# A change to a kernel

A Trainium2 kernel in raw Bass. Each change is traced through the code before it is run; then its result is given, and at the end why.

## The inputs

From the reference program:

~~~python
D_MODEL = 1024
BATCH = 1
SEQ = 512
DEPTH = 2
DEC_BATCH = 1
DEC_SEQ = 64
PAST_LEN = 256
CHUNK = 64
EPS = 1e-6
ROPE_THETA = 10000.0
D_FF = 2816
NEG = -1e30
MLP_CHUNK = 128
A_GROUPS = 4
A_GDIM = 64
A_WIDTH = A_GROUPS * A_GDIM
B_HEADS = 8
B_KV_HEADS = 2
B_HEAD_DIM = 64
B_GROUP = B_HEADS // B_KV_HEADS
B_Q = B_HEADS * B_HEAD_DIM
B_KV = B_KV_HEADS * B_HEAD_DIM
WINDOW = 128
C_HEADS = 4
C_Q_LORA = 384
C_KV_LORA = 128
C_NOPE = 64
C_ROPE = 32
C_V = 64
MLA_Q_BLOCK = 128
SPLIT_SIZES = (A_WIDTH, A_WIDTH, B_Q, B_KV, B_KV, C_Q_LORA, C_KV_LORA, C_ROPE)
D_IN = sum(SPLIT_SIZES)
D_MIX = A_WIDTH + B_Q + C_HEADS * C_V
kernel_name = "hymba_chunk_stream_encoder_step"
_drawn_inputs = setup_inputs
def setup_inputs(seed: int = 0) -> dict:
    key = jax.random.key(seed)
    ks = iter(jax.random.split(key, 32))
    def nrm(shape, scale):
        return jax.random.normal(next(ks), shape, jnp.float32) * scale
    def gain(shape):
        return 1.0 + nrm(shape, 0.02)
    swa_c = min(WINDOW, PAST_LEN)
    return {
        "x_prompt": nrm((BATCH, SEQ, D_MODEL), 1.0),
        "x_sample": nrm((DEC_BATCH, DEC_SEQ, D_MODEL), 1.0),
        "cache_swa_k": nrm((DEPTH, DEC_BATCH, swa_c, B_KV_HEADS, B_HEAD_DIM), 1.0),
        "cache_swa_v": nrm((DEPTH, DEC_BATCH, swa_c, B_KV_HEADS, B_HEAD_DIM), 1.0),
        "cache_mla_ckv": nrm((DEPTH, DEC_BATCH, PAST_LEN, C_KV_LORA), 1.0),
        "cache_mla_kpe": nrm((DEPTH, DEC_BATCH, PAST_LEN, C_ROPE), 1.0),
        "norm_ffn1": gain((DEPTH, D_MODEL)),
        "w1_gate": nrm((DEPTH, D_MODEL, D_FF), D_MODEL ** -0.5),
        "w1_up": nrm((DEPTH, D_MODEL, D_FF), D_MODEL ** -0.5),
        "w1_down": nrm((DEPTH, D_FF, D_MODEL), D_FF ** -0.5),
        "norm_mix": gain((DEPTH, D_MODEL)),
        "w_in": nrm((DEPTH, D_MODEL, D_IN), D_MODEL ** -0.5),
        "cm_w_s": nrm((DEPTH, A_GROUPS, MLP_CHUNK, MLP_CHUNK), MLP_CHUNK ** -0.5),
        "cm_b": 1.0 + nrm((DEPTH, A_GROUPS, MLP_CHUNK), 0.1),
        "swa_sink": nrm((DEPTH, B_HEADS), 0.5),
        "mla_norm_q": gain((DEPTH, C_Q_LORA)),
        "mla_w_uq": nrm((DEPTH, C_Q_LORA, C_HEADS * (C_NOPE + C_ROPE)), C_Q_LORA ** -0.5),
        "mla_w_uk": nrm((DEPTH, C_HEADS, C_KV_LORA, C_NOPE), C_KV_LORA ** -0.5),
        "mla_w_uv": nrm((DEPTH, C_HEADS, C_KV_LORA, C_V), C_KV_LORA ** -0.5),
        "mla_norm_kv": gain((DEPTH, C_KV_LORA)),
        "w_out": nrm((DEPTH, D_MIX, D_MODEL), D_MIX ** -0.5),
        "norm_ffn2": gain((DEPTH, D_MODEL)),
        "w2_gate": nrm((DEPTH, D_MODEL, D_FF), D_MODEL ** -0.5),
        "w2_up": nrm((DEPTH, D_MODEL, D_FF), D_MODEL ** -0.5),
        "w2_down": nrm((DEPTH, D_FF, D_MODEL), D_FF ** -0.5),
        "norm_final": gain((D_MODEL,)),
    }
def setup_inputs(seed=0):
    import zlib
    import numpy as np
    out = dict(_drawn_inputs(seed))
    spreads = {}
    factors = {'norm_ffn1': 4.591,
     'swa_sink': 64.0,
     'mla_norm_q': 8.0,
     'mla_norm_kv': 2.875,
     'norm_ffn2': 5.832,
     'norm_final': 7.832,
     'cache_swa_k': 4.142,
     'cache_swa_v': 3.46,
     'cache_mla_ckv': 6.667,
     'cache_mla_kpe': 8.0,
     'cm_b': 4.206}
    for name, (base, spread) in spreads.items():
        noise = np.random.default_rng([zlib.crc32(name.encode()), seed]).standard_normal(out[name].shape)
        drawn = base * np.exp(spread * noise) if base else spread * noise
        out[name] = __import__('jax').numpy.asarray(drawn.astype(out[name].dtype))
    for name, factor in factors.items():
        out[name] = (out[name] * factor).astype(out[name].dtype)
    return out
~~~

## The kernel

This version passes the check below. Parts that the changes do not touch are left out, as marked.

~~~python
from contextlib import ExitStack
import concourse.bass as bass
import numpy as np
from concourse import mybir
F32 = mybir.dt.float32
F32R = mybir.dt.float32r
ACT = mybir.ActivationFunctionType
ALU = mybir.AluOpType
AX_X = mybir.AxisListType.X
P = 128
D_MODEL, D_FF, DEPTH = 1024, 2816, 2
SEQ, DEC = 512, 64
NT = SEQ + DEC
HALF = NT // 2
THIRD_T = NT // 3
KD = D_MODEL // P
# ... lines 17 to 31 left out
TILES = [(t * P, min(P, NT - t * P)) for t in range(5)]
# ... lines 33 to 35 left out
DOWN_SLOTS = 2 * KD
F1D = 0
ZIN = F1D + DOWN_SLOTS
AB = ZIN + len(WIN)
CC = AB + 6
F2D = CC + 2
SLOTS = F2D + DOWN_SLOTS
KEY_SLOT = ZIN + WIN.index("kpe")
assert all(x % RING == 0 for x in (F1D, ZIN, AB, F2D, SLOTS))
MP = KF // 2
SETS = 2 * MP
KP = KD // 2
PHASE = 7 * SETS
A11, A12, S1, S2, S3, S4, A22 = range(7)
B11, B21, B22, T1, T2, T3, T4 = range(7)
ALONE, FIRST, SECOND, THIRD = range(4)
DOWN_ORDER = [16, 17, 18, 19] + list(range(7)) + [20, 21, 15]
DOWN_K = 7
NP = len(DOWN_ORDER)
BLOCK_K = 7
EVEN_K, ODD_K = slice(BLOCK_K, BLOCK_K + KD, 2), slice(BLOCK_K + 1, BLOCK_K + KD, 2)
DOWN_PAIR = [0, 1, 3, 2, 2, 2, 2, 3]
H_PARTS = 8
def down_first(n):
    return (15, 15, 0, 0)[n] if n < 4 else (0, 15)[n % 2]
def down_tile_of(n):
    return n % 2 if n < 4 else n // 2
def down_unit(g, j):
    return ((0 if g % 2 else 4) + j) % 8
def down_set(ph, g):
# ... lines 66 to 68 left out
PRODUCTS = {A11: (B11, ALONE, None), A12: (B21, FIRST, 0), S1: (T1, SECOND, 0), S2: (T2, FIRST, 1),
            S3: (T3, SECOND, 1), S4: (B22, THIRD, 0), A22: (T4, THIRD, 1)}
C11, C12, C21, C22, U2, U4, U3, P1 = range(8)
def squared(layer, w):
    return w == 0 or layer + 1 == DEPTH
# ... lines 74 to 97 left out
MLA_TILES = [1, 3, 4, 2, 0]
# ... lines 99 to 117 left out
    t0, nq = TILES[i]
    keys = [(-1, WINDOW), (4, DEC)] if i == 4 else ([(i - 1, P)] if i else []) + [(i, P)]
    return i, jj, t0, nq, keys
def mla_unit(n):
    i, pair = MLA_TILES[n // 2], n % 2
    t0, nq = TILES[i]
# ... lines 124 to 212 left out
        for engine, name in evacuated(prior):
# ... lines 214 to 247 left out
G_FFN1, G_MIX, G_FFN2, G_Q, G_KV = 0, 24, 40, 56, 62
N_GAINS = 64
def build(nc, a, outs):
    ctx = ExitStack()
    with ctx:
# ... lines 253 to 275 left out
        rms = sb("rms", [P, NT])
        sq_sum = sb("sq_sum", [P, NT])
        sq_tmp = sb("sq_tmp", [P, NT])
        ident = sb("ident", [P, P])
        root_tok = sb("root_tok", [P, 5])
        rot64 = sb("rot64", [P, P])
        rep32 = sb("rep32", [2 * C_ROPE, P])
        mean_d = sb("mean_d", [P, P])
        gains = sb("gains", [P, N_GAINS])
        eps = sb("eps", [P, 3])
# ... lines 286 to 320 left out
        down_acc = at("down_sums", [P, 5, HALF], F32, x0 + 4 * 2 * 3 * HALF * 4 + 4 * 2 * 2 * P * 4)
        y_in = at("y_in", [P, KD, NT], F32, x0)
# ... lines 323 to 385 left out
        ps = [ctx.enter_context(nc.psum_tensor(f"pair{p}", [P, 2, 512], F32)) for p in range(4)]
# ... lines 387 to 392 left out
        def sem(name):
            return ctx.enter_context(nc.semaphore(name))
        waits_passed = sem("waits_passed")
        raw_loaded = [sem(f"raw_loaded{r}") for r in range(RAW)]
        high_ready, low_ready, slot_used = sem("high_ready"), sem("low_ready"), sem("slot_used")
        key_high, key_low = sem("key_high"), sem("key_low")
        ident_in, consts_in, gain_rows_in = sem("ident_in"), sem("consts_in"), sem("gain_rows_in")
        x_in = [sem(f"x_in{f}") for f in range(4)]
        x_sample_in = sem("x_sample_in")
        const_made, gains_T, gains_ready = sem("const_made"), sem("gains_transposed"), sem("gains_ready")
        xT_done = sem("xT_done")
        h_ready, xh_ready, x_ready = sem("h_ready"), sem("xh_ready"), sem("x_ready")
        sq_made, sq_added = sem("sq_made"), sem("sq_added")
        sum_done, root_done, rms_ready = sem("sum_done"), sem("root_done"), sem("rms_ready")
        g_scaled, silu_done, prod_ready = sem("g_scaled"), sem("silu_done"), sem("prod_ready")
        set_in = [sem(f"set_in{b}") for b in range(2)]
        chunk_high, chunk_sum, chunk_used = sem("chunk_high"), sem("chunk_sum"), sem("chunk_used")
        low_by_dve, low_by_pool = sem("low_by_dve"), sem("low_by_pool")
        left_made, out_made = sem("left_made"), sem("out_made")
        b12_high, b12_ready = sem("b12_high"), sem("b12_ready")
        t_even, t_odd, t_sum = sem("t_even"), sem("t_odd"), sem("t_sum")
        t_high = [sem(f"t_high{n}") for n in range(4)]
        t_ready = [sem(f"t_ready{n}") for n in range(7)]
        fh_ready, f_ready = sem("hidden_high_ready"), sem("hidden_ready")
        c_part_done = sem("c_part_done")
        cleared = sem("sq_sum_cleared")
        pe_step, act_step, dve_step = sem("pe_step"), sem("act_step"), sem("dve_step")
        sign_made = sem("sign_made")
        mix_in, table_in, mix_stored = sem("mix_in"), sem("table_in"), sem("mix_stored")
        y_done, y_stored, y_scale = sem("y_done"), sem("y_stored"), sem("y_scale")
# ... lines 423 to 428 stand in the diff
        d_left, d_out, d_scaled, h_part = sem("down_left"), sem("down_out"), sem("down_scaled"), sem("h_part")
        dt_sum, dt_high, dt_ready = sem("down_t_sum"), sem("down_t_high"), sem("down_t_ready")
        h_by_act, plain_low = sem("h_by_act"), sem("plain_low")
        def stand_alone(eng):
            eng.sem_inc(waits_passed, 1)
        def slot_done(eng, layer, s, ahead=0):
            eng.wait_ge(slot_used, layer * SLOTS + ahead + (RING + s + 1))
        def pe_did(eng, layer, name):
            if name in SLOT_ENDS:
                slot_done(eng, layer, SLOT_ENDS[name])
# ... lines 439 to 444 left out
        def updates(layer, phase):
            return KD + layer * (3 * KD) + KD * phase
# ... lines 447 to 451 left out
        def _(sp):
            sp.dma_start(ident[:, :], a["const"][0]).then_inc(ident_in, 16)
            sp.dma_start(x_tok[0:DEC, 4, :], a["x_sample"][0]).then_inc(x_sample_in, 16)
# ... lines 455 to 459 left out
            sp.dma_start(mean_d[:, :], a["const"][3]).then_inc(consts_in, 16)
# ... lines 461 to 471 left out
            def gate_up(layer, w, w_up, w_gate):
# ... lines 473 to 477 left out
                sp.wait_ge(low_ready, layer * SLOTS + ((F1D, F2D)[w] + RAW))
                if w == 0:
                    if layer == 0:
                        sp.wait_ge(x_in[2], 16)
                    else:
                        sp.wait_ge(h_part, H_PARTS * (2 * layer))
# ... lines 484 to 489 left out
                else:
                    sp.wait_ge(h_ready, updates(layer, 1) + 1)
# ... lines 492 to 504 left out
            def down(layer, base_slot, w, phase):
                def plain(n):
                    k0, m = down_first(n), down_tile_of(n)
                    src = w[layer, k0 * P:(k0 + DOWN_K) * P, m * P:(m + 1) * P].rearrange("(k p) n -> p k n", p=P)
                    into(base_slot + n, layer, 0, [(tiles(base_slot + n, DOWN_K, 1), src)])
                def block_set(g):
                    d = down_set(phase, g)
                    if g == 0:
                        sp.wait_ge(prod_ready, (phase + 1) * KF)
                    else:
                        sp.wait_ge(d_low, 7 * d)
                    stand_alone(sp)
                    src = w[layer, BLOCK_K * P:(BLOCK_K + KD) * P, 2 * g * P:2 * (g + 1) * P].rearrange("(k p) n -> p k n", p=P)
                    sp.dma_start(down_raw[:, :, :, :].rearrange("p q e c -> p (q e) c"), src).then_inc(down_in, 16)
                for n in range(4):
                    plain(n)
                block_set(0)
                plain(4)
                plain(5)
                for g in range(4):
                    plain(2 * g + 6)
                    plain(2 * g + 7)
                    if g < 3:
                        block_set(g + 1)
                plain(14)
                plain(15)
            def w_in(layer, zs_):
                src = a["w_in"][layer].rearrange("(k p) n -> p k n", p=P)
                if zs_[0] == WIN[0]:
                    sp.wait_ge(h_part, H_PARTS * (2 * layer + 1))
# ... lines 535 to 641 left out
            for t, (t0, n) in enumerate(TILES):
                sp.wait_ge(y_left, t + 1)
# ... lines 644 to 649 left out
        def _(pool):
# ... lines 651 to 685 left out
            def ffn(layer, w, d):
# ... lines 687 to 691 left out
                pool.wait_ge(low_ready, layer * SLOTS + (d + RAW + DOWN_SLOTS))
# ... lines 693 to 698 left out
        def _(act):
# ... lines 700 to 711 left out
            def square(m, count):
                act.wait_ge(h_ready, count + (m + 1))
                nc.scalar.activation(squares[m][:, :], h[:, m, :], ACT.Square).then_inc(sq_made, 1)
            def square_in_turn(m, count, added):
                act.wait_ge(h_ready, count + (m + 1))
                act.wait_ge(sq_added, added + (m + 1))
                stand_alone(act)
                nc.scalar.activation(sq_tmp[:, :], h[:, m, :], ACT.Square).then_inc(sq_made, 1)
            def absorb(m, count, gain_col):
                act.wait_ge(h_ready, count + (m + 1))
                nc.scalar.activation(xh[:, m, :], h[:, m, :], ACT.Copy, scale=gain_at(gain_col + m)).then_inc(xh_ready, 1)
            def even(ph, p, count, gain_col):
                act.wait_ge(h_ready, count + (2 * p + 1))
# ... lines 725 to 730 left out
            def odd(ph, p, count, gain_col):
                act.wait_ge(h_ready, count + (2 * p + 2))
# ... lines 733 to 746 left out
            def root(count, sums):
                act.wait_ge(sum_done, 2 * count + 2)
                nc.scalar.activation(sq_tmp[0:96, 0:THIRD_T], sums, ACT.Sqrt, bias=eps[0:96, 0:1]).then_inc(root_done, 2)
            def keep_scale(ph, part, pair, half):
                act.wait_ge(scale_made, 2 * ph + part + 1)
                dst, src = (rms[:, 0:2 * THIRD_T], ps[pair][:, 0, 0:2 * THIRD_T]) if part == 0 else (rms[:, 2 * THIRD_T:NT], ps[pair][:, half, 0:THIRD_T])
                nc.scalar.activation(dst, src, ACT.Copy).then_inc(rms_spread, 1)
            def gate_up(layer, w, base_slot, slot_free):
# ... lines 755 to 760 left out
                def during(i, b):
                    q = set_number(layer, w, i, b)
                    opens = isinstance(i, int) and i == 0
                    last = isinstance(i, int) and i == MP - 1 and b == 1
# ... lines 765 to 838 left out
            def down(layer, w, base_slot, tail):
# ... lines 840 to 855 left out
                for g in range(4):
# ... lines 857 to 860 left out
                    if g in (1, 2):
                        act.wait_ge(h_ready, updates(layer, 2 * w) + 2 * g)
                    elif g == 3:
                        act.wait_ge(h_part, H_PARTS * ph + 6)
                    stand_alone(act)
                    nc.scalar.activation(down_acc[:, 4, :], ps[ALONE][:, 0, 0:HALF], ACT.Copy).then_inc(d_left, 1)
# ... lines 867 to 888 left out
                    slot_done(act, layer, base_slot + 2 * g + 6)
                    down_chunk(ph, g + 1, S3)
                    down_chunk(ph, g + 1, S4)
                    slot_done(act, layer, base_slot + 2 * g + 7)
                    down_chunk(ph, g + 1, A22)
            def down_square(layer, w, m):
                square_in_turn(m, updates(layer, 2 * w), 2 * KD * layer + KD * w)
            def down_to_mixing(layer):
                def tail():
                    for m in range(KD):
                        absorb(m, updates(layer, 0), layer * KD + G_MIX)
                        if m >= 4:
                            down_square(layer, 0, m)
                        if m in (5, 6):
                            high(layer, ZIN + m - 5)
                down(layer, 0, F1D, tail)
            def down_to_gate_up(layer):
                count, ph, gain_col = updates(layer, 2), 2 * layer + 2, layer * KD + (G_FFN1 + KD)
# ... lines 907 to 913 stand in the diff
                        if m == 5:
                            slot_done(act, layer, F2D + 14)
                    opening(ph, q, count, gain_col, room, lambda r: slot_done(act, layer, F2D + 12 + r))
                down(layer, 1, F2D, tail)
            def plain_chunks(q, b, n):
# ... lines 919 to 921 left out
            def opening(ph, q, count, gain_col, ahead, free):
                for p in range(KP):
                    act.wait_ge(h_ready, count + (2 * p + 1))
                    for half, (dst, signal) in enumerate(((tr[p // 2][:, seat(p), 0, B11, :], t_high[0]), (b12[:, p, 0, :], b12_high))):
                        nc.scalar.activation(dst, h[:, 2 * p, half * HALF:(half + 1) * HALF], ACT.Copy, scale=gain_at(gain_col + 2 * p)).then_inc(signal, 1)
                    ahead(2 * p)
                    act.wait_ge(h_ready, count + (2 * p + 2))
# ... lines 929 to 971 left out
            def mixing(layer):
# ... lines 973 to 985 left out
                for step in MIX:
# ... lines 987 to 1027 left out
                    if kind == "ME":
                        i, pair, t0, nq, keys = mla_unit(arg)
# ... lines 1030 to 1096 left out
                    elif kind == "MO":
                        i, pair, t0, nq, keys = mla_unit(arg)
                        copy(mh[:, 6 + pair, t0:t0 + nq], ps[p][:, 0, 0:nq], f"{step}.0")
                assert emitted[0] == len(ACT_STEPS)
            for f in range(4):
                c = slice(f * (D_MODEL // 4), (f + 1) * (D_MODEL // 4))
# ... lines 1103 to 1115 left out
            for layer in range(DEPTH):
                gate_up(layer, 0, F1D, (lambda r: slot_done(act, layer - 1, F2D + 12 + r)) if layer else (lambda r: None))
                down_to_mixing(layer)
                mixing(layer)
                act.wait_ge(mix_stored, (layer + 1) * (16 * N_STORES))
                opening(2 * layer + 1, set_number(layer, 1, 0, 0), updates(layer, 1), layer * KD + G_FFN2,
# ... lines 1122 to 1134 stand in the diff
            def product(p, tiles3, first=True, last=True, before=None):
                n = len(tiles3)
                for k, (w_h, w_l, x_h, x_l) in enumerate(tiles3):
                    if before is not None:
                        before(k)
                    for q, (w, x) in enumerate(((w_h, x_h), (w_h, x_l), (w_l, x_h))):
                        for half in range(2):
                            mm = nc.tensor.matmul(ps[p][:, half, 0:HALF], w, x[:, half * HALF:(half + 1) * HALF],
                                                  start=first and k == 0 and q == 0, stop=last and k == n - 1 and q == 2)
                return mm
            def low_in(layer, s, ahead=0):
                pe.wait_ge(low_ready, layer * SLOTS + ahead + (s + 1 + RAW))
            def tile_w(s, k, off=0):
                c = slice(off + k * P, off + (k + 1) * P)
# ... lines 1149 to 1151 left out
            def mean_of(src, p=3):
                for half in range(2):
                    mm = nc.tensor.matmul(ps[p][:, half, 0:HALF], mean_d[:, :], src[:, half * HALF:(half + 1) * HALF], start=True, stop=True)
                return mm
            def gate_up(layer, w, x_count):
                ph = 2 * layer + w
                def one_set(i, b):
                    q = set_number(layer, w, i, b)
                    opens = isinstance(i, int) and i == 0
                    first = opens and b == 0
                    after_plain = isinstance(i, int) and i == 1 and b == 0
                    for j in range(7):
                        t, pair, half = PRODUCTS[j]
# ... lines 1165 to 1168 left out
                        if opens and (b == 0 and j in (A11, A12, S1, S4)):
                            pe.wait_ge(h_ready, x_count + {A11: 5, A12: 6, S1: 7, S4: 8}[j])
# ... lines 1171 to 1176 left out
                        if j == A11 and opens and b == 1:
                            pe.wait_ge(root_done, 2 * ph + 2)
# ... lines 1179 to 1192 left out
                def sum_thirds(pair, half, parts):
# ... lines 1194 to 1197 left out
                    mm.then_inc(sum_done, 2)
                def mean_square():
                    pe.wait_ge(sq_added, 2 * KD * layer + 1)
# ... lines 1201 to 1212 left out
                def plain_tile(b, n):
                    q = set_number(layer, w, 0, b)
                    pe.wait_ge(h_ready, x_count + (5 + 2 * b + n))
# ... lines 1216 to 1223 left out
                    for at_k, (e, p) in enumerate(order):
                            j = 4 * b + 2 * n + e
                            if arrival:
                                for signal, count in ((t_ready[B21], ph * KP),) if e else ((t_ready[B11], ph * KP), (b12_ready, plain_before(layer, w) * KP)):
                                    pe.wait_ge(signal, count + (p + 1))
                            for k, (c, x) in enumerate(((ch, 0), (ch, 1), (cl, 0))):
                                for half in range(2):
                                    src = tr[p // 2][:, seat(p), x, B21 + half, :] if e else b12[:, p, x, :] if half else tr[p // 2][:, seat(p), x, B11, :]
                                    mm = nc.tensor.matmul(ps[2 * b + n][:, half, 0:HALF], c[:, j, p, :], src,
# ... lines 1233 to 1236 left out
                pe.wait_ge(sq_made, x_count + KD)
                pe.wait_ge(h_ready, x_count + KD)
                sum_thirds(3, 0, squares)
                plain_tile(1, 0)
                pe.wait_ge(root_done, 2 * ph + 2)
                pe.wait_ge(left_made, set_number(layer, w, 0, 0) + 2)
                for part in range(2):
                    spread_thirds(part, FIRST, part)
                plain_tile(1, 1)
                one_set(1, 0)
                one_set(1, 1)
                with pe.Fori(2, MP) as i:
                    for b in range(2):
# ... lines 1250 to 1256 stand in the diff
                    return (*tile_w(s, i), fh[:, k, :], fl[:, k, :])
                def block_part(t, p, x):
                    src = (fh, fl)[x]
                    return {B11: src[:, BLOCK_K + 2 * p, 0:HALF], B21: src[:, BLOCK_K + 2 * p + 1, 0:HALF],
                            B22: src[:, BLOCK_K + 2 * p + 1, HALF:], T4: src[:, BLOCK_K + 2 * p, HALF:]}.get(t, td[:, p, x, min(max(t - T1, 0), 2), :])
                def plain(m):
                    for n in range(2):
                        s = base_slot + 2 * m + n
# ... lines 1265 to 1270 stand in the diff
                        t, pair, half = PRODUCTS[j]
                        pe.wait_ge(d_low, 7 * n + j + 1)
                        if g == 0:
                            pe.wait_ge(dt_ready, 6 * ph + {B11: 1, B21: 2, T1: 3, T2: 4, T3: 5, B22: 2, T4: 6}[t])
                            if j in (A11, A12, S4):
                                pe.wait_ge(h_part, H_PARTS * ph + {A11: 1, A12: 2, S4: 3}[j])
# ... lines 1277 to 1280 left out
                        elif j == S1:
                            if g < 3:
                                pe.wait_ge(h_part, H_PARTS * ph + g + 3)
                            else:
                                pe.wait_ge(h_ready, updates(layer, phase) + 6)
                        elif j == S4:
                            pe.wait_ge(d_out, 4 * n)
                        out = ps[pair][:, 0 if pair == ALONE else half, 0:HALF]
# ... lines 1289 to 1294 left out
                for m, ks in ((0, DOWN_ORDER[:4]), (1, DOWN_ORDER[:4]), (0, DOWN_ORDER[4:]), (1, DOWN_ORDER[4:])):
                    if m and ks[0] == 16:
                        pe.wait_ge(out_made, 4 * q + 2)
                    for k in ks:
                        s = base_slot + m + (0 if k >= 15 else 2)
                        if k in (16, 0):
                            low_in(layer, s)
                        pe.wait_ge(f_ready, NP * ph + DOWN_ORDER.index(k) + 1)
                        mm = product(m, [down_tile(s, k - 15 if k >= 15 else k, k)], first=k == 16, last=k == 15)
                    if k == 15:
                        mm.then_inc(slot_used, 3 if m else 1)
                pe.wait_ge(out_made, 4 * q + 4)
                plain(2)
                for g in range(4):
                    block_set(g)
# ... lines 1310 to 1316 stand in the diff
                    kind, arg = split(step)
                    if step not in PAIRS:
                        continue
                    p = psum_pair(step)
                    by_scalar, by_vector = tensor_needs(step)
                    if by_scalar:
# ... lines 1323 to 1327 left out
                    if step in SLOT_STARTS:
                        low_in(layer, SLOT_STARTS[step])
# ... lines 1330 to 1345 left out
                    elif kind == "sumx":
                        pe.wait_ge(sq_added, 2 * KD * layer + (KD + 1))
# ... lines 1348 to 1413 left out
                    elif kind == "MS":
                        i, pair, t0, nq, keys = mla_unit(arg)
# ... lines 1416 to 1448 left out
                    elif kind == "MO":
                        i, pair, t0, nq, keys = mla_unit(arg)
# ... lines 1451 to 1462 left out
            def c_part(layer):
                for m in range(KD):
# ... lines 1465 to 1472 left out
                    if m >= 4:
                        pe.wait_ge(h_ready, updates(layer, 1) + (m - 3))
# ... lines 1475 to 1478 left out
            for n in range(3):
                nc.tensor.matmul(ps[0][:, 0, 0:HALF], sq_sum[:, 0:P], sq_sum[:, 0:HALF], start=True, stop=True)
            pe.wait_ge(ident_in, 16)
            for m in range(KD):
                if m == 3:
                    pe.wait_ge(gain_rows_in, 6 * 16)
                    nc.tensor.transpose(ps[3][:, 1, 0:N_GAINS], g_rows[:, :], ident[0:N_GAINS, 0:N_GAINS]).then_inc(gains_T, 1)
                    pe.wait_ge(gains_ready, 1)
                if m >= 4:
                    pe.wait_ge(h_ready, m - 3)
                for t, (t0, n) in enumerate(TILES):
                    if t == 0 and m % 2 == 0:
                        pe.wait_ge(x_in[m // 2], 16)
                    if t == 4 and m == 0:
                        pe.wait_ge(x_sample_in, 16)
                    dst = ps[m % 4][:, 0, t * P:(t + 1) * P] if t < 4 else ps[m % 4][:, 1, 0:n]
# ... lines 1495 to 1534 stand in the diff
                gain = gains[:, gain_col:gain_col + 1] if isinstance(gain_col, int) else gains[:, bass.ds(gain_col, 1)]
                dve.wait_ge(h_ready, count + 1)
                dve.wait_ge(xh_ready, x_count + 1)
                nc.vector.scalar_tensor_tensor(out=xl[:, m, :], in0=h[:, m, :], scalar=gain, in1=xh[:, m, :].bitcast(F32),
                                               op0=ALU.mult, op1=ALU.subtract).then_inc(x_ready, 1)
            def add_square(made, added):
                dve.wait_ge(sq_made, made + 1)
                dve.wait_ge(sq_added, added + 1)
                nc.vector.tensor_tensor(sq_sum[:, :], sq_sum[:, :], sq_tmp[:, :], ALU.add).then_inc(sq_added, 1)
            def add_out(m, p, scale):
                nc.vector.scalar_tensor_tensor(out=two_h(m), in0=halves(p), scalar=scale, in1=two_h(m),
                                               op0=ALU.mult, op1=ALU.add).then_inc(h_ready, 1)
            def add_down(ph, m, count):
                scratch = down_acc[:, 0:2, :]
                if m:
                    dve.wait_ge(h_part, H_PARTS * ph + (m if m < 5 else 6 if m == 5 else 8))
                if m >= 3:
                    dve.wait_ge(h_ready, count + (2, 4, 5, 6, 7)[m - 3])
                nc.vector.scalar_tensor_tensor(out=scratch, in0=halves(DOWN_PAIR[m]), scalar=0.5, in1=two(rms[:, :]),
                                               op0=ALU.mult, op1=ALU.mult).then_inc(out_scaled, 1)
                dve.wait_ge(out_scaled, ph * KD + (m + 1))
                if m >= 5:
                    dve.wait_ge(h_part, H_PARTS * ph + (m + 1))
                    dve.wait_ge(h_ready, count + m)
                ins = nc.vector.tensor_tensor(two_h(m), scratch, two_h(m), ALU.add)
                ins.then_inc(h_part if m < 5 else h_ready, 1)
            def block_first(ph, g, count):
                n = down_set(ph, g)
                c11, u4, u2, u3, c22 = range(5)
                dve.wait_ge(h_part, H_PARTS * ph + g + 3)
                dve.wait_ge(h_ready, count + 2 * g)
# ... lines 1566 to 1569 left out
                nc.vector.tensor_tensor(down_acc[:, c11:u2 + 1:2, :], halves(FIRST), down_acc[:, c22:c22 + 1, :].broadcast_to([P, 2, HALF]),
                                        ALU.add).then_inc(d_out, 1)
            def block_second(ph, g):
# ... lines 1573 to 1576 left out
                nc.vector.tensor_tensor(down_acc[:, u4:u3 + 1:2, :], halves(SECOND), down_acc[:, u2:u2 + 1, :].broadcast_to([P, 2, HALF]),
                                        ALU.add).then_inc(d_out, 1)
                dve.wait_ge(d_out, 4 * n + 2)
                nc.vector.tensor_tensor(down_acc[:, c22, :], ps[SECOND][:, 0, 0:HALF], down_acc[:, u3, :], ALU.add).then_inc(d_out, 1)
            def block_third(ph, g):
# ... lines 1582 to 1585 left out
                nc.vector.tensor_tensor(down_acc[:, u4:u3 + 1:2, :], halves(THIRD), down_acc[:, u4:u3 + 1:2, :], ALU.add).then_inc(d_out, 1)
                dve.wait_ge(d_out, 4 * n + 4)
                for e in range(2):
                    part = down_acc[:, 3 * e:3 * e + 2, :]
                    nc.vector.scalar_tensor_tensor(out=part, in0=part, scalar=0.5, in1=two(rms[:, :]), op0=ALU.mult, op1=ALU.mult).then_inc(d_scaled, 1)
                for e in range(2):
                    m, part = 2 * g + e, down_acc[:, 3 * e:3 * e + 2, :]
                    dve.wait_ge(d_scaled, 2 * n + e + 1)
                    if m < 5:
                        dve.wait_ge(h_part, H_PARTS * ph + m + 1)
                    ins = nc.vector.tensor_tensor(two_h(m), part, two_h(m), ALU.add)
                    ins.then_inc(h_ready if m < 5 else h_part, 1)
# ... lines 1598 to 1651 left out
            def clear_sum(count):
                nc.vector.memset(sq_sum[:, :], 0.0).then_inc(cleared, 1)
                dve.wait_ge(cleared, count + 1)
                stand_alone(dve)
            def make_scale(ph):
                dve.wait_ge(root_done, 2 * ph + 2)
                nc.vector.reciprocal(sq_tmp[0:96, 0:THIRD_T], sq_tmp[0:96, 0:THIRD_T]).then_inc(rms_ready, 1)
# ... lines 1659 to 1679 left out
            def gain_of(col):
                return gains[:, col:col + 1]
            def even_sum(ph, p, count, gain_col, x=None):
                dve.wait_ge(h_ready, count + (2 * p + 1))
                dve.wait_ge(t_even, ph * KP + (p + 1))
                nc.vector.scalar_tensor_tensor(out=tf[p // 2][:, seat(p), 1, T1, :], in0=h[:, 2 * p, HALF:], scalar=gain_of(gain_col + 2 * p), in1=tf[p // 2][:, seat(p), 1, B11, :] if x is None else x,
                                               op0=ALU.mult, op1=ALU.subtract).then_inc(t_sum, 1)
            def odd_sums(ph, p, gain_col, x=None):
# ... lines 1688 to 1694 left out
                nc.vector.scalar_tensor_tensor(out=tf[p // 2][:, seat(p), 1, T3, :], in0=h[:, 2 * p, HALF:], scalar=gain_of(gain_col + 2 * p), in1=x22,
                                               op0=ALU.mult, op1=ALU.subtract).then_inc(t_sum, 1)
            def t_low(ph, p, t):
                part = slice(t, t + (2 if t == B21 else 1))
# ... lines 1699 to 1701 left out
                nc.vector.tensor_tensor(tr[p // 2][:, seat(p), 1, part, :], tf[p // 2][:, seat(p), 1, part, :], tr[p // 2][:, seat(p), 0, part, :].bitcast(F32), ALU.subtract).then_inc(t_ready[t], 1)
# ... lines 1703 to 1706 left out
            def gate_up(layer, w, base_slot):
                ph = 2 * layer + w
                def tile_out(i, n):
# ... lines 1710 to 1713 left out
                    nc.vector.tensor_tensor(out, acc[1][:, 2 * n:2 * n + 2, :], acc[0][:, 2 * n:2 * n + 2, :], ALU.mult).then_inc(prod_ready, 1)
                def first_sums(q, b):
                    dve.wait_ge(left_made, q + 1)
                    nc.vector.tensor_tensor(acc[b][:, C11:U2 + 1:U2, :], halves(FIRST), acc[b][:, P1:P1 + 1, :].broadcast_to([P, 2, HALF]),
                                            ALU.add).then_inc(out_made, 1)
                def second_sums(q, b):
                    dve.wait_ge(out_made, 4 * q + 1)
                    nc.vector.tensor_tensor(acc[b][:, U4:U3 + 1, :], halves(SECOND), acc[b][:, U2:U2 + 1, :].broadcast_to([P, 2, HALF]),
                                            ALU.add).then_inc(out_made, 1)
                    dve.wait_ge(out_made, 4 * q + 2)
                    nc.vector.tensor_tensor(acc[b][:, C22, :], ps[SECOND][:, 0, 0:HALF], acc[b][:, U3, :], ALU.add).then_inc(out_made, 1)
                def third_sums(q, b):
                    nc.vector.tensor_tensor(acc[b][:, C12:C21 + 1, :], halves(THIRD), acc[b][:, U4:U3 + 1, :], ALU.add).then_inc(out_made, 1)
                def scale_gate(q, n):
                    dve.wait_ge(out_made, 4 * q + 4)
                    g = acc[1][:, 2 * n:2 * n + 2, :]
                    nc.vector.tensor_tensor(g, g, two(rms[:, :]), ALU.mult).then_inc(g_scaled, 1)
                def during(i, b):
                    q = set_number(layer, w, i, b)
                    opens = isinstance(i, int) and i == 0
                    first = opens and b == 0
                    last = isinstance(i, int) and i == MP - 1 and b == 1
# ... lines 1736 to 1793 left out
                def plain_tiles():
# ... lines 1795 to 1813 left out
                    for n in range(2):
# ... lines 1815 to 1817 left out
                        nc.vector.tensor_tensor(acc[1][:, 2 * n:2 * n + 2, :], halves(2 + n), two(rms[:, :]), ALU.mult).then_inc(g_scaled, 1)
# ... lines 1819 to 1838 left out
            def down(layer, w, base_slot, tail):
# ... lines 1840 to 1907 left out
            def down_to_mixing(layer):
                if layer == 0:
                    dve.wait_ge(consts_in, 4 * 16)
                    nc.vector.tensor_reduce(eps[:, 1:2], rot64[:, :], AX_X, ALU.add).then_inc(sign_made, 1)
                    dve.wait_ge(sign_made, 1)
                count = updates(layer, 0)
# ... lines 1914 to 1917 left out
                        absorb_low(m, count + m, layer * KD + m, layer * KD + G_MIX + m)
                        if m >= 4:
                            square_of(m)
                down(layer, 0, F1D, tail)
            def down_to_gate_up(layer):
                count, ph, gain_col = updates(layer, 2), 2 * layer + 2, layer * KD + (G_FFN1 + KD)
# ... lines 1924 to 1930 stand in the diff
                            nc.vector.tensor_scalar(y_in[:, m, :], h[:, m, :], gain_of(gain_col + m), None, ALU.mult).then_inc(y_ready, 1)
                            if m >= 4:
                                square_of(m)
                        return
                    dve.sem_inc(sq_added, KD)
                    def arrive(m):
# ... lines 1937 to 1939 left out
                down(layer, 1, F2D, tail)
            def plain_chunk_low(q, b, n):
                dve.wait_ge(chunk_high, 7 * q + (3, 7)[n])
                js = slice(4 * b + 2 * n, 4 * b + 2 * n + 2)
                src = set_raw[b][:, :, :, n * P:(n + 1) * P].rearrange("p q e c -> p e q c")
                nc.vector.tensor_tensor(cl[:, js], src, ch[:, js].bitcast(F32), ALU.subtract).then_inc(plain_low, 1)
            def opening(ph, q, b12_before, gain_col, arrive):
                def low(out, x, m, high, signal):
                    nc.vector.scalar_tensor_tensor(out=out, in0=x, scalar=gain_of(gain_col + m), in1=high.bitcast(F32),
                                                   op0=ALU.mult, op1=ALU.subtract).then_inc(signal, 1)
# ... lines 1950 to 1968 left out
            def mixing(layer):
# ... lines 1970 to 1984 left out
                for step in MIX:
# ... lines 1986 to 1994 left out
                    if kind == "z":
                        if arg == "k":
                            adid("sumx.0")
                            nc.vector.reciprocal(rms[:, :], rms[:, :]).then_inc(rms_ready, 1)
# ... lines 1999 to 2132 left out
                    elif kind == "MO":
                        i, pair, t0, nq, keys = mla_unit(arg)
# ... lines 2135 to 2140 left out
            nc.vector.memset(eps[:, :], EPS).then_inc(const_made, 1)
            nc.vector.memset(sq_sum[:, :], 0.0).then_inc(const_made, 1)
            nc.vector.memset(root_tok[:, :], 1.0).then_inc(const_made, 1)
            dve.sem_inc(sq_added, 1)
            dve.wait_ge(const_made, 3)
            def arrive(m):
                if m % 2 == 0:
                    dve.wait_ge(h_by_act, m // 2 + 1)
                    if m:
                        dve.wait_ge(h_ready, m)
                    dve.sem_inc(h_ready, 1)
                else:
                    dve.wait_ge(xT_done, m + 1)
                    nc.vector.tensor_copy(h[:, m, :], flat(m % 4)[:, 0:NT]).then_inc(h_ready, 1)
            opening(0, 0, 0, 0, arrive)
            for layer in range(DEPTH):
# ... lines 2157 to 2160 left out
                def mixed(m):
                    if m == 0:
                        dve_did(dve, layer, DVE_STEPS[-1])
                    if m % 4 == 3:
                        slot_done(dve, layer, CC + m // 4)
                    else:
                        dve.wait_ge(c_part_done, layer * (KD - 2) + (m - m // 4 + 1))
                    add_out(m, m % 4, 1.0)
# ... lines 2169 to 2180 stand in the diff
        "norm_ffn2", "w2_gate", "w2_up", "w2_down", "norm_final"]
_OUTS = [(1, SEQ, D_MODEL), (1, DEC, D_MODEL),
         (DEPTH, 1, WINDOW, B_KV_HEADS, B_DIM), (DEPTH, 1, WINDOW, B_KV_HEADS, B_DIM),
         (DEPTH, 1, SEQ, C_KV), (DEPTH, 1, SEQ, C_ROPE),
         (DEPTH, 1, DEC, B_KV_HEADS, B_DIM), (DEPTH, 1, DEC, B_KV_HEADS, B_DIM),
         (DEPTH, 1, DEC, C_KV), (DEPTH, 1, DEC, C_ROPE), (DEPTH, 1, DEC, A_WIDTH)]
def matrices():
    out = np.zeros((5, P, P), np.float32)
    out[0] = np.eye(P)
    for n, d in ((1, B_DIM), (2, C_ROPE)):
        for m in range(P):
            first = m % d < d // 2
            out[n, m + d // 2 if first else m - d // 2, m] = -1.0 if first else 1.0
# ... lines 2194 to 2196 left out
def rope_tables():
    pos = np.concatenate([np.arange(SEQ), PAST + np.arange(DEC)]).astype(np.float32)
    out = []
    for d in (B_DIM, C_ROPE):
        half = d // 2
# ... lines 2202 to 2224 left out
~~~

## The check

Each version is built for the chip and then run in the instruction-level simulator with its race detector on. The run must end, and the outputs must be finite and agree with the reference within bounds. A version can fail by a data race, a semaphore race, a deadlock, NaN or inf, wrong values, a read of memory that it has not written, or a refusal by the build. The simulator fills memory that was never written with NaN and refuses most reads of bytes that still belong to an earlier tile. The race detector takes semaphore waits and drains, with what follows from them, as order. Queue order serves between TensorE's matmuls and transposes, except in the row-tile case below; on another engine it does not order a compute instruction's write after an earlier compute instruction's read, whatever the distance. It also counts as data races, when nothing orders them, two engines on one PSUM bank and 32-partition quadrant, reads included; two matmuls from different row tiles of one tiling mode into one bank and quadrant; and two Pool instructions in which different Q7 cores both read or both write the same 16 partitions, the cores being counted from each operand's start partition. A wait on an engine's compute instruction covers its earlier compute instructions. Most reads of SBUF or PSUM bytes last written under another tensor's name are refused, padding included.

## Change 1, to the kernel above

~~~diff
--- before.py
+++ after.py
@@ -423,6 +423,7 @@
         rms_spread, scale_made = sem("rms_spread"), sem("scale_made")
         y_ready, out_scaled = sem("y_ready"), sem("out_scaled")
         y_left, y_right = sem("y_left"), sem("y_right")
+        last_half, last_h = sem("last_tile_half"), sem("last_h_half")
         down_in = sem("down_in")
         d_high, d_sum, d_used = sem("down_chunk_high"), sem("down_chunk_sum"), sem("down_chunk_used")
         d_low = sem("down_chunk_low")
@@ -907,7 +908,7 @@
                 q = set_number(layer + 1, 0, 0, 0)
                 def tail():
                     if layer + 1 == DEPTH:
-                        for m in range(4, KD):
+                        for m in range(4, KD - 1):
                             down_square(layer, 1, m)
                         return
                     def room(m):
@@ -1122,13 +1123,30 @@
                         lambda m: None, lambda r: slot_done(act, layer, CC - 2 + r))
                 gate_up(layer, 1, F2D, lambda r: slot_done(act, layer, CC - 2 + r))
                 down_to_gate_up(layer)
-            act.wait_ge(sum_done, 4 * DEPTH + 1)
-            nc.scalar.activation(root_tok[:, 0:4], ps[3][:, 0, 0:4], ACT.Sqrt, bias=eps[:, 0:1]).then_inc(root_done, 1)
-            nc.scalar.activation(root_tok[0:DEC, 4:5], ps[3][0:DEC, 0, 4:5], ACT.Sqrt, bias=eps[0:DEC, 0:1]).then_inc(root_done, 1)
-            act.wait_ge(y_scale, 1)
-            for t, (t0, n) in enumerate(TILES):
+            last = updates(DEPTH, 0)
+            def last_square(half):
+                part = slice(half * HALF, (half + 1) * HALF)
+                act.wait_ge(last_h, half + 1)
+                if half == 0:
+                    act.wait_ge(sq_added, 2 * KD * DEPTH)
+                nc.scalar.activation(sq_tmp[:, part], h[:, KD - 1, part], ACT.Square).then_inc(sq_made, 1)
+            def y_half(t):
+                t0, n = TILES[t]
                 act.wait_ge(y_done, t + 1)
                 nc.scalar.activation(y_tok[0:n, t, 0:512], ps[t % 4][0:n, 0, :], ACT.Copy, scale=root_tok[0:n, t:t + 1]).then_inc(y_left, 1)
+            last_square(0)
+            act.wait_ge(sum_done, 4 * DEPTH + 1)
+            nc.scalar.activation(root_tok[:, 0:2], ps[3][:, 0, HALF:HALF + 2], ACT.Sqrt, bias=eps[:, 0:1]).then_inc(root_done, 1)
+            act.wait_ge(y_scale, 1)
+            for t in range(2):
+                y_half(t)
+            last_square(1)
+            act.wait_ge(sum_done, 4 * DEPTH + 2)
+            nc.scalar.activation(root_tok[:, 2:4], ps[3][:, 1, HALF + 2:HALF + 4], ACT.Sqrt, bias=eps[:, 0:1]).then_inc(root_done, 1)
+            nc.scalar.activation(root_tok[0:DEC, 4:5], ps[3][0:DEC, 1, HALF + 4:HALF + 5], ACT.Sqrt, bias=eps[0:DEC, 0:1]).then_inc(root_done, 1)
+            act.wait_ge(y_scale, 2)
+            for t in range(2, 5):
+                y_half(t)
         @block.tensor
         def _(pe):
             pe.sem_inc(slot_used, RING)
@@ -1250,7 +1268,7 @@
                         one_set(i, b)
             def release(mm):
                 mm.then_inc(slot_used, 1)
-            def down(layer, w, base_slot, phase):
+            def down(layer, w, base_slot, phase, between=None):
                 ph = 2 * layer + w
                 q = set_number(layer, w, MP - 1, 1)
                 def down_tile(s, i, k):
@@ -1265,6 +1283,22 @@
                         low_in(layer, s)
                         k0 = down_first(2 * m + n)
                         release(product(DOWN_PAIR[m], [down_tile(s, i, k0 + i) for i in range(DOWN_K)], first=n == 0, last=n == 1))
+                def plain_by_halves(m, between):
+                    for half in range(2):
+                        for n in range(2):
+                            s = base_slot + 2 * m + n
+                            low_in(layer, s)
+                            for i in range(DOWN_K):
+                                w_h, w_l, f_h, f_l = down_tile(s, i, down_first(2 * m + n) + i)
+                                for k, (c, x) in enumerate(((w_h, f_h), (w_h, f_l), (w_l, f_h))):
+                                    mm = nc.tensor.matmul(ps[DOWN_PAIR[m]][:, half, 0:HALF], c, x[:, half * HALF:(half + 1) * HALF],
+                                                          start=n == 0 and i == 0 and k == 0, stop=n == 1 and i == DOWN_K - 1 and k == 2)
+                            if half:
+                                release(mm)
+                            elif n:
+                                mm.then_inc(last_half, 1)
+                            if half and n == 0:
+                                between()
                 def block_set(g):
                     n = down_set(ph, g)
                     for j in range(7):
@@ -1310,7 +1344,10 @@
                     pe.wait_ge(d_out, 4 * down_set(ph, g) + 3)
                     plain(g + 3)
                 pe.wait_ge(d_out, 4 * down_set(ph, 3) + 4)
-                plain(7)
+                if between is None:
+                    plain(7)
+                else:
+                    plain_by_halves(7, between)
             def mixing(layer):
                 s = ZIN
                 for step in MIX:
@@ -1495,40 +1532,58 @@
                     mm = nc.tensor.transpose(dst, x_tok[0:n, t, m * P:(m + 1) * P], ident[0:n, 0:n])
                 mm.then_inc(xT_done, 1)
             pe.wait_ge(consts_in, 4 * 16)
+            last = updates(DEPTH, 0)
+            def y_chunk(t, m):
+                t0, n = TILES[t]
+                dst = ps[t % 4][0:n, m // 4, (m % 4) * P:(m % 4 + 1) * P]
+                return nc.tensor.transpose(dst, y_in[:, m, t0:t0 + n], ident[:, :])
+            def square_sum(t, src, half, first, end):
+                t0, n = TILES[t]
+                return nc.tensor.matmul(ps[3][0:n, half, HALF + t:HALF + t + 1], src[:, t0:t0 + n], mean_d[:, 0:1], start=first, stop=end)
+            def early_tokens():
+                pe.wait_ge(h_ready, last - 1)
+                pe.wait_ge(y_ready, KD - 1)
+                pe.wait_ge(sq_added, 2 * KD * DEPTH)
+                for t in range(2):
+                    square_sum(t, sq_sum, 0, True, False)
+                pe.wait_ge(sq_made, last)
+                for t in range(2):
+                    mm = square_sum(t, sq_tmp, 0, False, True)
+                mm.then_inc(sum_done, 1)
+                pe.wait_ge(y_ready, KD)
+                for t in range(2):
+                    for m in range(KD):
+                        mm = y_chunk(t, m)
+                    mm.then_inc(y_done, 1)
             for layer in range(DEPTH):
                 gate_up(layer, 0, updates(layer, -1))
                 down(layer, 0, F1D, 0)
                 mixing(layer)
                 c_part(layer)
                 gate_up(layer, 1, updates(layer, 1))
-                down(layer, 1, F2D, 2)
-            last = updates(DEPTH, 0)
-            def y_chunk(t, m):
-                t0, n = TILES[t]
-                dst = ps[t % 4][0:n, m // 4, (m % 4) * P:(m % 4 + 1) * P]
-                return nc.tensor.transpose(dst, y_in[:, m, t0:t0 + n], ident[:, :])
-            for t in range(3):
-                pe.wait_ge(h_ready, last - 3 + t)
-                if t == 0:
-                    pe.wait_ge(y_ready, KD - 1)
-                for m in range(KD - 1):
-                    y_chunk(t, m)
-            pe.wait_ge(sq_added, 2 * KD * DEPTH + 1)
-            for t, (t0, n) in enumerate(TILES):
-                mm = nc.tensor.matmul(ps[3][0:n, 0, t:t + 1], sq_sum[:, t0:t0 + n], mean_d[:, 0:1], start=True, stop=True)
+                down(layer, 1, F2D, 2, early_tokens if layer + 1 == DEPTH else None)
+            for t in (2, 3, 4):
+                square_sum(t, sq_sum, 1, True, False)
+            for m in range(KD - 1):
+                y_chunk(2, m)
+            pe.wait_ge(root_done, 4 * DEPTH + 1)
+            for m in range(KD // 2):
+                y_chunk(3, m)
+            pe.wait_ge(sq_made, last + 1)
+            for t in (2, 3, 4):
+                mm = square_sum(t, sq_tmp, 1, False, True)
             mm.then_inc(sum_done, 1)
-            pe.wait_ge(y_ready, KD)
-            for t in range(3):
-                y_chunk(t, KD - 1).then_inc(y_done, 1)
-            for t in (3, 4):
-                if t == 3:
-                    pe.wait_ge(root_done, 4 * DEPTH + 2)
-                else:
-                    pe.wait_ge(y_left, 1)
-                    pe.wait_ge(y_right, 1)
-                for m in range(KD):
-                    mm = y_chunk(t, m)
-                mm.then_inc(y_done, 1)
+            pe.wait_ge(y_ready, KD + 1)
+            y_chunk(2, KD - 1).then_inc(y_done, 1)
+            pe.wait_ge(y_left, 1)
+            pe.wait_ge(y_right, 1)
+            for m in range(KD - 1):
+                y_chunk(4, m)
+            pe.wait_ge(root_done, 4 * DEPTH + 3)
+            for m in range(KD // 2, KD):
+                mm = y_chunk(3, m)
+            mm.then_inc(y_done, 1)
+            y_chunk(4, KD - 1).then_inc(y_done, 1)
         @block.vector
         def _(dve):
             def absorb_low(m, count, x_count, gain_col):
@@ -1924,7 +1979,7 @@
                 q = set_number(layer + 1, 0, 0, 0)
                 def tail(plain_out, square_of):
                     if layer + 1 == DEPTH:
-                        for m in range(KD):
+                        for m in range(KD - 1):
                             if m >= 6:
                                 plain_out(m)
                             dve.wait_ge(h_ready, count + m + 1)
@@ -2169,12 +2224,39 @@
                 opening(2 * layer + 1, set_number(layer, 1, 0, 0), plain_before(layer, 1), layer * KD + G_FFN2, mixed)
                 gate_up(layer, 1, F2D)
                 down_to_gate_up(layer)
-            dve.wait_ge(root_done, 4 * DEPTH + 2)
-            nc.vector.reciprocal(root_tok[:, :], root_tok[:, :]).then_inc(y_scale, 1)
-            dve.wait_ge(y_scale, 1)
-            for t, (t0, n) in enumerate(TILES):
+            last, ph = updates(DEPTH, 0), 2 * DEPTH - 1
+            def last_update(half):
+                part, m = slice(half * HALF, (half + 1) * HALF), KD - 1
+                scratch = down_acc[:, half, :]
+                if half:
+                    slot_done(dve, DEPTH - 1, F2D + DOWN_SLOTS - 1)
+                else:
+                    dve.wait_ge(h_part, H_PARTS * ph + KD)
+                    dve.wait_ge(h_ready, last - 1)
+                    dve.wait_ge(last_half, 1)
+                nc.vector.scalar_tensor_tensor(out=scratch, in0=ps[DOWN_PAIR[m]][:, half, 0:HALF], scalar=0.5, in1=rms[:, part],
+                                               op0=ALU.mult, op1=ALU.mult).then_inc(out_scaled, 1)
+                dve.wait_ge(out_scaled, ph * KD + (m + 1 + half))
+                nc.vector.tensor_tensor(h[:, m, part], scratch, h[:, m, part], ALU.add).then_inc(last_h, 1)
+                dve.wait_ge(last_h, half + 1)
+                nc.vector.tensor_scalar(y_in[:, m, part], h[:, m, part], gain_of((DEPTH - 1) * KD + G_FFN1 + KD + m), None, ALU.mult).then_inc(y_ready, 1)
+            def y_scales(part, signal):
+                nc.vector.reciprocal(root_tok[:, part], root_tok[:, part]).then_inc(y_scale, 1)
+                dve.wait_ge(y_scale, signal)
+            def y_half(t):
+                t0, n = TILES[t]
                 dve.wait_ge(y_done, t + 1)
                 nc.vector.tensor_scalar(y_tok[0:n, t, 512:1024], ps[t % 4][0:n, 1, :], root_tok[0:n, t:t + 1], None, ALU.mult).then_inc(y_right, 1)
+            last_update(0)
+            dve.wait_ge(root_done, 4 * DEPTH + 1)
+            y_scales(slice(0, 2), 1)
+            for t in range(2):
+                y_half(t)
+            last_update(1)
+            dve.wait_ge(root_done, 4 * DEPTH + 3)
+            y_scales(slice(2, 5), 2)
+            for t in range(2, 5):
+                y_half(t)
 _INS = ["x_prompt", "x_sample", "cache_swa_k", "cache_swa_v", "cache_mla_ckv", "cache_mla_kpe",
         "norm_ffn1", "w1_gate", "w1_up", "w1_down", "norm_mix", "w_in", "cm_w_s", "cm_b", "swa_sink",
         "mla_norm_q", "mla_w_uq", "mla_w_uk", "mla_w_uv", "mla_norm_kv", "w_out",
~~~

### Trace

1. Hunks in order.
- Semaphores `last_half` and `last_h` are added.
- ACT tail of the last layer squares only m = 4..6.
- ACT ending: `last_square` per half into `sq_tmp`, roots from `ps[3]` bank 0 then bank 1, `y_half`.
- PE `down` gains `between`; `plain_by_halves` writes `ps[3]` (DOWN_PAIR[7] = 3) one half at a time.
- PE `early_tokens` and ending: `square_sum` into `ps[3]` columns 288+t, transposes into `ps[t % 4]`.
- DVE tail loops m = 0..6; `last_update` does m = 7 per half; `y_scales` is split.

2. Constants. HALF = 288, KD = 8, last = 8 + 48 = 56, 2·KD·DEPTH = 32, ph = 3. Tokens 0..255 (tiles 0, 1) lie in half 0. Tile 2 (256..383) spans both halves; tiles 3, 4 lie in half 1.

3. Counts. `square_in_turn(m)` waits `sq_added >= 24 + m + 1`, so the add of m raises it to 26 + m. With m = 7 dropped, the final value is 32, matching both new waits. The old wait of 33 agrees with m = 7 giving 33. `sq_made`: the passing wait `sq_made >= x_count + KD` for the last gate_up is 40 + 8 = 48. Seven down squares give 55, `last_square(0)` gives 56 = last, `last_square(1)` gives 57. The waits agree. `h_ready` ends at 48 + 7 = 55 = last − 1. `out_scaled`: the last `add_down` is m = 6, giving 24 + 7 = 31; the halves wait 32 and 33, which fits. `y_ready`: 7, then 8, then 9. `sum_done` and `root_done` start from 8: 9, 10 and 9, 10, 11. Every wait has a matching increment.

4. PE order in `plain_by_halves`. Half 0, n = 0 and n = 1, writes bank `ps[3][:,0]`, last matmul increments `last_half`. Half 1, n = 0 opens the group in `ps[3][:,1]` with `start`, releases slot F2D+14, then `between()` runs. Half 1, n = 1 closes the group and releases F2D+15. Two releases as before, so `slot_done(..., F2D + 15)` marks the end of half 1.

5. Can `early_tokens` deadlock? It needs `h_ready` 55, `y_ready` 7, `sq_added` 32, all from m ≤ 6. `plain_out(6)` is left out; tile 6 uses slots 12, 13 by `plain(m)`, finished before plain 7. `sq_made` 56 needs `last_h` 1, which needs `last_half`, already issued. `y_ready` 8 comes from `last_update(0)`. ACT `y_half(0..1)` waits `y_done` from `early_tokens` and `y_scale` 1, which needs `root_done` 9 and `sum_done` 9. No cycle. The ending needs `last_update(1)`, which waits slot 15, released before the ending. The chain resolves.

6. Bank `ps[3][:,0]`. PE writes 0:288 in half 0 and increments `last_half`. DVE waits `last_half >= 1` and reads `ps[3][:, 0, 0:HALF]` in `last_update(0)`, incrementing `out_scaled` to 32. PE next writes this bank in `early_tokens`:
`square_sum(t, sq_sum, 0, True, False)` into columns 288, 289.
Its waits are `h_ready >= 55`, `y_ready >= 7`, `sq_added >= 32`. Does any of them follow the DVE read?
- `h_ready` 55 comes from `add_down(6)`, in the tail before `last_update(0)`.
- `y_ready` 7 comes from the `tensor_scalar` of m = 6, also earlier.
- `sq_added` 32 comes from `square_of(6)`, the last instruction of the tail, which precedes the read in DVE program order.

None of them is incremented by the read or by a later DVE instruction. In the other direction, DVE waits only `h_part`, `h_ready` and `last_half`, which covers PE up to the end of half 0, not these matmuls. The first wait that covers the read is `sq_made >= last`, placed after the two `start` matmuls. The output covers 128 partitions, as does the read. The Trainium skill, "PSUM — Partial Sum Buffer", states that a TensorE write and a VectorE read on one bank and quadrant collide even at disjoint columns. The check counts this as a data race. The pair is unordered on every schedule.

7. Accumulation bits in that same bank. `square_sum(0, ..., True, False)` then `square_sum(1, ..., True, False)` open two groups in one bank. The same skill page says a first matmul clears the written bits of the whole bank on the quadrants it writes. The start for t = 1 clears column 288's bit. The later `square_sum(0, sq_tmp, 0, False, True)` then overwrites instead of adding, so tile 0's mean square holds only feature tile 7. In bank 1, the start for t = 3 clears t = 2's bit. The start for t = 4 (64 partitions) clears quadrants 0 and 1 for t = 3. The scales for those tokens become roughly √8 too large: wrong finite values on a chip.

8. Bank `ps[3][:,1]`. After the loop, PE issues `square_sum(t, sq_sum, 1, True, False)` for t = 2, 3, 4 with no wait. DVE reads `ps[3][:, 1, 0:HALF]` in `last_update(1)` after slot 15's release, which precedes these matmuls. Nothing orders the two: a second bank conflict of the same kind, later in the program. The starts clear bits only, so the data of the half survives.

9. Remaining PSUM uses. `y_chunk(0..1, m)` writes `ps[0]`, `ps[1]` after `y_ready >= 8`, which covers all earlier DVE reads; PE also waited `d_out` for set 3. `y_chunk(2, m)` writes `ps[2]`, last read by `add_down(6)`, covered by `h_ready` 55. `y_chunk(3, 0..3)` writes bank 0 after `root_done >= 9`, which follows the ACT root and the earlier DVE read. `y_chunk(3, 4..7)` writes bank 1 after `root_done >= 11` and `y_ready >= 9`. `y_chunk(4, m)` reuses `ps[0]` after `y_left` and `y_right` 1. These close.

10. SBUF. `last_square(0)` overwrites `sq_tmp[:, 0:288]` after `sq_added >= 32`, so the DVE add of m = 6 has read it. `last_square(1)` writes 288:576, disjoint from the columns 0:256 that the early matmuls read, and the late matmuls wait `sq_made` 57. `y_in[:, 7, 0:288]` is ready at `y_ready` 8 for tiles 0, 1; tile 2's last chunk waits 9. `down_acc[:, half]` as scratch: half 0 waits `h_ready` 55; half 1 follows `y_scale` 1, a later DVE instruction. The layout of `y_tok` against other tensors is left out. The new VectorE and ScalarE operands are fp32 with at most one PSUM input each, legal for their engines.

11. Weighing. Three faults stand: the bank 0 conflict of step 6, the bank 1 conflict of step 8, and the cleared accumulation bits of step 7. The step 6 conflict arises during the run, at the first `square_sum` of `early_tokens`, and is unordered whatever the timing. The cleared bits come later, at the start for t = 1. The forecast is a data race on `ps[3]` bank 0 between the PE matmul and the DVE read in `last_update(0)`.

Verdict before the run: it fails with a data race (chance of passing: 2 in 100).

### Result

The version failed with a data race.

~~~text
PsumBankConflict: PSUM bank conflict (core 0): PE WRITE(pair3) and the earlier DVE READ(pair3) both use PSUM bank 6, partitions 0-31, and nothing orders them: the earlier instruction is DVE instruction #2431 and engine PE is only synchronized with DVE instructions through #2430.
Prior Instruction I-19458 : DVE TensorScalarPtr wait:S[last_tile_half]>=1 out=[dt.float32@down_sums_81_set:[[1440, 128], [1, 288]]] in=[dt.float32@pair3_set:[[1024, 128], [1, 288]], 0.5, dt.float32@rms_set:[[576, 128], [1, 288]]] op0=AluOpType.mult reverse0=False op1=AluOpType.mult reverse1=False apply_transpose=False is_tensor_scalar_addr=False is_scalar_tensor_tensor=True is_tensor_tensor_scan=False negate_second_output=False  update:S[out_scaled]++1
Current Instruction I-14868 :  PE Matmult wait:S[sq_added]>=32 out=[dt.float32@pair3_set+288:[[1024, 128], [1, 1]]] in=[dt.float32@mean_d_set:[[128, 128], [1, 1]], dt.float32@sq_sum_set:[[576, 128], [1, 128]]] start_tensor_calc=True stop_tensor_calc=False tile_size=(128, 128) tile_position=(0, 0) 
~~~

## Trying a fix

Step 6 found it: DVE #2431 is `last_update(0)` reading `pair3`, bank 6; PE's `sq_added>=32` start is synchronized only through #2430. Waiting `sq_made` before each start orders it, and likewise cures step 8; pairing each token tile's two matmuls cures step 7's cleared bits.

~~~diff
--- before.py
+++ after.py
@@ -1545,8 +1545,7 @@
                 pe.wait_ge(y_ready, KD - 1)
                 pe.wait_ge(sq_added, 2 * KD * DEPTH)
+                pe.wait_ge(sq_made, last)
                 for t in range(2):
                     square_sum(t, sq_sum, 0, True, False)
-                pe.wait_ge(sq_made, last)
-                for t in range(2):
                     mm = square_sum(t, sq_tmp, 0, False, True)
                 mm.then_inc(sum_done, 1)
@@ -1563,6 +1562,4 @@
                 gate_up(layer, 1, updates(layer, 1))
                 down(layer, 1, F2D, 2, early_tokens if layer + 1 == DEPTH else None)
-            for t in (2, 3, 4):
-                square_sum(t, sq_sum, 1, True, False)
             for m in range(KD - 1):
                 y_chunk(2, m)
@@ -1572,4 +1569,5 @@
             pe.wait_ge(sq_made, last + 1)
             for t in (2, 3, 4):
+                square_sum(t, sq_sum, 1, True, False)
                 mm = square_sum(t, sq_tmp, 1, False, True)
             mm.then_inc(sum_done, 1)
~~~

`sq_made` 56 and 57 follow `last_h` 1 and 2, hence both DVE reads. Each tile's sum closes before the next start clears bits, and its data stays. No semaphore count changes, and neither wait closes a cycle, since `last_update` needs only matmuls issued earlier. The remaining risk is the left-out layout: `y_tok` is now written while the second half of slot 15 still runs, so an overlap with its operands would race. Chance of passing: 76 in 100.

The patched version passed the check.

In the pass the race detector reported no conflict and the outputs agreed with the reference within bounds; the patched version was not run on a chip. The patch cures the fault. It gives up the head start of the `sq_sum` matmuls over the square of m = 7 and keeps the rest of the change. The `y_tok` overlap that the forecast feared rested on left-out lines, and the race detector reported none. No run tested the regrouping apart from the waits.

## Why change 1 failed

The rule is in the Trainium skill, "PSUM — Partial Sum Buffer": a TensorE write and a VectorE read may not use one bank and quadrant at once, even at disjoint columns. In the earlier passing kernel the sums waited for `2 * KD * DEPTH + 1`, the add of m = 7's square, which follows DVE's read of `ps[3]`.

A chip would be harmed when the two overlap: that page reports a collision error and wrong data for the reader. Overlap is possible, since the failing version's `sq_added` wait can release PE just as DVE starts the read (not run).

The trace in hindsight. Step 6 decided it, naming the exact pair, and the message's instruction numbers bear out its reading of the `sq_added` wait.

Steps 3 and 5 rested in part on left-out lines: the squares of m = 0..3 and `plain_out`.

The faults of steps 7 and 8 were not run, as the check stopped first. The patched version has neither: each token tile's sum closes before the next start in its bank, and the sums in `ps[3][:, 1]` follow `pe.wait_ge(sq_made, last + 1)`.

To carry over. When a matmul and an access by VectorE or ScalarE use one PSUM bank and quadrant, check that a chain of waits orders one after the other. For a matmul that comes after a read, the wait must rest on a signal from that read or from an instruction ordered after it. Disjoint columns in one bank and quadrant give no protection.
